# A change to a kernel

A Trainium2 kernel in raw Bass. Each change is traced through the code before it is run; then its result is given, and at the end why.

## The inputs

From the reference program:

~~~python
D_MODEL = 1024
BATCH = 1
SEQ = 512
DEPTH = 2
GRID_W = 64
CTX_LEN = 256
HEAD_DIM = 64
A_HEADS = 8
A_KV_HEADS = 2
C_HEADS = 8
C_KV_HEADS = 2
WINDOW = 128
BLOCK = 128
BRANCH_WIDTH = A_HEADS * HEAD_DIM
B_WIDTH = BRANCH_WIDTH
CONV_W = 3
N_BRANCH = 3
N_MOD = 6
ROPE_THETA = 10000.0
PEER_HEADS = 8
N_KEYS = 128
N_EXPERTS = N_KEYS * N_KEYS
PEER_TOPK = 16
PEER_QDIM = 256
PEER_BLOCK = 128
IN_COLS = (A_HEADS + 2 * A_KV_HEADS + C_HEADS + 2 * C_KV_HEADS) * HEAD_DIM + 3 * B_WIDTH + N_BRANCH * D_MODEL
DEEPNORM_ALPHA = (2 * DEPTH) ** 0.25
DEEPNORM_BETA = (8 * DEPTH) ** -0.25
LN_EPS = 1e-6
RMS_EPS = 1e-6
NEG_INF = -1e30
ATTN_SCALE = HEAD_DIM ** -0.5
kernel_name = 'hybrid_dit_gqa_conv_swa_peer'
_drawn_inputs = setup_inputs
def setup_inputs(seed: int = 0) -> dict:
    key = jax.random.key(seed)
    ks = jax.random.split(key, 21)
    L = DEPTH
    D = D_MODEL
    def nrm(k, shape, scale):
        return jax.random.normal(k, shape, jnp.float32) * scale
    return {
        'x': nrm(ks[0], (BATCH, SEQ, D), 1.0),
        'c': nrm(ks[1], (BATCH, D), 1.0),
        'ctx': nrm(ks[2], (BATCH, CTX_LEN, D), 1.0),
        'c_ctx': nrm(ks[3], (D,), 1.0),
        'w_mod': nrm(ks[4], (L, D, N_MOD * D), 0.5 * D ** -0.5),
        'b_mod': nrm(ks[5], (L, N_MOD * D), 0.02),
        'w_in': nrm(ks[6], (L, D, IN_COLS), D ** -0.5),
        'q_norm': 1.0 + nrm(ks[7], (L, HEAD_DIM), 0.02),
        'k_norm': 1.0 + nrm(ks[8], (L, HEAD_DIM), 0.02),
        'conv_w': nrm(ks[9], (L, CONV_W, B_WIDTH), CONV_W ** -0.5),
        'sink': nrm(ks[10], (L, C_HEADS), 0.5),
        'w_branch': nrm(ks[11], (L, N_BRANCH, BRANCH_WIDTH, D), DEEPNORM_BETA * BRANCH_WIDTH ** -0.5),
        'w_out': nrm(ks[12], (L, D, D), DEEPNORM_BETA * D ** -0.5),
        'ln1_g': 1.0 + nrm(ks[13], (L, D), 0.02),
        'ln1_b': nrm(ks[14], (L, D), 0.02),
        'w_pq': nrm(ks[15], (L, D, PEER_HEADS * PEER_QDIM), D ** -0.5),
        'sub_keys': nrm(ks[16], (L, PEER_HEADS, 2, N_KEYS, PEER_QDIM // 2), (PEER_QDIM // 2) ** -0.5),
        'u_tab': nrm(ks[17], (L, N_EXPERTS, D), D ** -0.5),
        'v_tab': nrm(ks[18], (L, N_EXPERTS, D), DEEPNORM_BETA * PEER_HEADS ** -0.5),
        'ln2_g': 1.0 + nrm(ks[19], (L, D), 0.02),
        'ln2_b': nrm(ks[20], (L, D), 0.02),
    }
def setup_inputs(seed=0):
    import zlib
    import numpy as np
    out = dict(_drawn_inputs(seed))
    spreads = {}
    factors = {'ctx': 8.0, 'c_ctx': 7.128, 'b_mod': 7.952, 'q_norm': 8.0, 'k_norm': 8.0, 'sink': 64.0}
    for name, (base, spread) in spreads.items():
        noise = np.random.default_rng([zlib.crc32(name.encode()), seed]).standard_normal(out[name].shape)
        drawn = base * np.exp(spread * noise) if base else spread * noise
        out[name] = __import__('jax').numpy.asarray(drawn.astype(out[name].dtype))
    for name, factor in factors.items():
        out[name] = (out[name] * factor).astype(out[name].dtype)
    return out
~~~

## The kernel

This version passes the check below. Parts that the changes do not touch are left out, as marked.

~~~python
from contextlib import ExitStack, contextmanager
import concourse.bass as bass
from concourse import mybir
P = 128
D = 1024
KD = D // P
LAYERS = 2
LAT, CTX = 4, 2
TILES = LAT + CTX
TOK = TILES * P
HD = 64
HEADS = 8
KV = 2
BW = HEADS * HD
BC = BW // P
QKV = 3 * BW
SCALE = HD ** -0.5
ALPHA = (2 * LAYERS) ** 0.25
# ... lines 19 to 24 stand in the diff
EXPERTS = NK * NK
UR, VR = 4, 8
GR = 4
GROUPS = TOPK // GR
# ... lines 29 to 33 left out
ds = bass.ds
class Chain:
# ... lines 36 to 40 left out
    def wait(self, alone=None):
        self.eng.wait_ge(self.sem, self.base + self.k)
        if alone is not None:
            self.eng.sem_inc(alone, 1)
    @contextmanager
    def loop(self, start, n, per):
        base, k = self.base, self.k
        with self.eng.Fori(start, start + n) as r:
            self.base, self.k = base + k + (r - start) * per, 0
            yield r
            assert self.k == per, ("increments of a round", self.k, "not", per)
        self.base, self.k = base, k + n * per
def hybrid_dit_peer(nc, x, ctx, cc, w_mod, b_mod, w_qkv, q_norm, k_norm, conv_w, sink, w_conv, w_gb,
                    w_out, ln1_g, ln1_b, w_pq, sub_keys, u_tab, v_tab, ln2_g, ln2_b, rope_c, rope_s,
                    out):
    with ExitStack() as stack:
        def sb(name, shape, dt=F32):
            return stack.enter_context(nc.sbuf_tensor(name, shape, dt))
        def sem(name):
            return stack.enter_context(nc.semaphore(name))
        x_all = sb("x_all", [P, TILES, D])
        ident = sb("ident", [P, P])
        zeros = sb("zeros", [P, P])
# ... lines 64 to 66 left out
        mask = sb("mask", [P, LAT, 2, P])
# ... lines 68 to 74 left out
        csilu = sb("csilu", [P, KD, 2])
# ... lines 76 to 87 left out
        def region(kb, *shape):
            n = 1
            for s in shape:
                n *= s
            a0 = int(kb * 256)
            assert a0 + n <= AK * 256, (kb, shape)
            v = arena[:, a0:a0 + n]
            if len(shape) == 2:
                return v.rearrange("p (a b) -> p a b", b=shape[1])
            if len(shape) == 3:
                return v.rearrange("p (a b c) -> p a b c", b=shape[1], c=shape[2])
            return v
        xT = region(0, KD, TOK)
        wqkv = region(24, KD, QKV)
# ... lines 102 to 113 left out
        rt = region(147, BW)
# ... lines 115 to 123 stand in the diff
        ysb = [region(92 + 2 * b, BW) for b in range(2)]
# ... lines 125 to 132 left out
        mT = region(96, KD, TOK)
        wout = region(120, KD, D)
# ... lines 135 to 148 stand in the diff
        sc = region(158, 2, P)
        sc2 = region(159, 2, P)
        cand = region(160, TOPK, TOPK)
        cand2 = region(161, TOPK, TOPK)
# ... lines 153 to 171 left out
        ps = stack.enter_context(nc.psum_tensor("ps", [P, 8 * BW], F32))
        def bank(b, lo=0, hi=BW):
            return ps[:, b * BW + lo:b * BW + hi]
        mods = nc.dram_tensor("mods", [LAYERS, 2, 6 * D], F32).ap()
        SH1, SC1, G1, SH2, SC2, G2 = range(6)
# ... lines 177 to 207 left out
        def give_credits(eng, who):
            for n in OWNER[who].split():
                if CREDIT[n]:
                    eng.sem_inc(s[n], CREDIT[n])
        def need(eng, name, n):
            eng.wait_ge(s[name], n + CREDIT.get(name, 0))
# ... lines 214 to 216 left out
        live = [TILES, LAT]
        block = stack.enter_context(nc.Block())
        @block.sync
        def _(sp):
# ... lines 221 to 250 stand in the diff
                        sp.dma_start(dst, src).then_inc(s["small_in"], 16)
# ... lines 252 to 258 stand in the diff
                        sp.wait_ge(s["cv_used"], 3 * BC * l + e - 3)
# ... lines 260 to 267 left out
                for j, src in enumerate((mod_row(l, 0, G1), mod_row(l, 1, G1), row_of(ln1_g[l:l + 1]), row_of(ln1_b[l:l + 1]))):
# ... lines 269 to 296 stand in the diff
            need(sp, "x_new", n_tiles[1] + LAT)
            sp.dma_start(out[0, (LAT - 1) * P:LAT * P, :], x_all[:, LAT - 1, :]).then_inc(s["x_out"], 16)
            sp.wait_ge(s["x_out"], 16 * LAT)
        @block.gpsimd
        def _(pool):
# ... lines 302 to 305 left out
            nc.gpsimd.memset(zeros[:], 0.0).then_inc(s["consts_made"], 1)
            nc.gpsimd.iota(iota16[:], [[1, TOPK]], base=0, channel_multiplier=0,
                           allow_small_or_imprecise_dtypes=True).then_inc(s["consts_made"], 1)
            nc.gpsimd.memset(mask[:], 0.0).then_inc(s["consts_made"], 1)
# ... lines 310 to 322 left out
            def head(i, i_idx, b):
                need(pool, "idx_done", i + 1)
                nc.gpsimd.tensor_copy(ist[b][:], idx[:, ds(i_idx * TOPK, TOPK)]).then_inc(s["idx_staged"], 1)
                pool.wait_ge(s["idx_staged"], i + 1)
                for q in range(GROUPS):
                    g = GROUPS * i + q
                    need(pool, "dots_done", UR * g)
                    pool.sem_inc(s["pool_turn"], 1)
                    for k in range(GR):
                        nc.gpsimd.indirect_dma_start(
                            ur[:, k, :], None, u_rows,
                            bass.IndirectOffsetOnAxis(ap=ist[b][:, q * GR + k:q * GR + k + 1], axis=0)
                        ).then_inc(u_in[k], 16)
                    need(pool, "v_used", g - 1)
                    pool.sem_inc(s["pool_turn"], 1)
                    for k in range(GR):
                        nc.gpsimd.indirect_dma_start(
                            vr[:, GR * (q % 2) + k, :], None, v_rows,
                            bass.IndirectOffsetOnAxis(ap=ist[b][:, q * GR + k:q * GR + k + 1], axis=0)
                        ).then_inc(v_in[GR * (q % 2) + k], 16)
# ... lines 343 to 348 left out
        def _(pe):
            give_credits(pe, "pe")
            pe.wait_ge(s["ident_made"], 2)
# ... lines 352 to 367 stand in the diff
                    pe.wait_ge(s["xm_done"], i + 1)
# ... lines 369 to 373 left out
                    pe.wait_ge(s["wqkv_in"], 16 * (l + 1))
# ... lines 375 to 390 left out
            def attend(u, t, branch, lat, yt_before):
                kT, v = (kTa, va) if branch == 0 else (kTc, vc)
                local = lat and branch == 1
                def scores(h):
                    hh = HEADS * u + h
# ... lines 396 to 403 left out
                    else:
                        if lat:
                            mm(bank(o, P, BW), q, kT[:, g, ds(t * P, 3 * P)])
# ... lines 407 to 415 stand in the diff
                    for j in range(first, TILES):
# ... lines 417 to 422 stand in the diff
                        need(pe, "y_done", u)
                    for j in range(first, TILES):
                        if branch == 0:
                            vj = v[:, j, g * HD:(g + 1) * HD]
                        elif j < 4:
                            vj = v[:, ds(t + (j - 1), 1), g * HD:(g + 1) * HD].rearrange("p o d -> p (o d)")
                        else:
                            vj = v[:, j + 2, g * HD:(g + 1) * HD]
# ... lines 431 to 443 stand in the diff
                for k in range(BC):
                    m = nc.tensor.transpose(bank(7, k * P, (k + 1) * P), ysb[branch][:, k * P:(k + 1) * P], ident[:])
# ... lines 446 to 460 left out
            def convolution(l):
                for c in range(BC):
                    if c or l:
                        need(pe, "cv_done", BC * l + c)
                    for j, name in enumerate(("xb_mm", "gc_mm", "gb_mm")):
# ... lines 466 to 470 left out
                        pe.sem_inc(s["cv_used"], 1)
            def merge(l):
                need(pe, "cv_done", BC * (l + 1))
                pe.wait_ge(s["yb_done"], BC * (l + 1))
                with pe.Fori(0, 4) as r:
                    for e6 in range(6):
# ... lines 477 to 480 left out
                        over_tokens(l, 4 * b, lambda k: gbw[b][:, k, :], xT, KD).then_inc(s["g_mm"], 1)
                        over_tokens(l, 4 * b + 2, lambda k: gbw[b][:, KD + k, :], yT[i], BC).then_inc(s["b_mm"], 1)
            def project_out(l):
                pe.wait_ge(s["mT_done"], 24 * (l + 1))
                pe.wait_ge(s["wout_in"], 16 * (l + 1))
                for t in range(live[l]):
                    need(pe, "y_read", n_tiles[l] + t - 1)
# ... lines 488 to 492 left out
            def turn_h(n):
                need(pe, "hn_done", n + 1)
                need(pe, "hT_done", n)
# ... lines 496 to 502 stand in the diff
                    for k in range(GR):
                        slot = GR * (q % 2) + k
                        pe.wait_ge(v_in[slot], 16 * (2 * i + q // 2 + 1))
                        pe.wait_ge(s["diag_done"], GR * g + k + 1)
                        mm(bank(0), dg[:, slot, :], vr[:, slot, 0:BW], False, True)
# ... lines 508 to 529 stand in the diff
                        m = mm(bank(7, k * P, (k + 1) * P), qT_sb[:, k, :],
# ... lines 531 to 560 stand in the diff
                    project(l, 0, LAT, True)
                    project(l, LAT, CTX, False)
# ... lines 563 to 568 left out
        def _(act):
            give_credits(act, "act")
            def copy(o, i, name):
                nc.scalar.copy(o, i).then_inc(s[name], 1)
# ... lines 573 to 602 left out
            def attend(u, t, branch, lat, l, yt_before):
                first = 0 if lat and branch == 0 else 1 if lat else 4
# ... lines 605 to 611 left out
                def evacuate(h):
                    hh = HEADS * u + h
# ... lines 614 to 650 left out
            def std(n):
                act.wait_ge(s["var_done"], n + 1)
                nc.scalar.activation(sd[:, 1:2], sd[:, 0:1], ACT.Sqrt).then_inc(s["std_done"], 1)
            def copy_hT(n):
# ... lines 655 to 661 stand in the diff
                    need(act, "dots_done", GR * (g + 1))
# ... lines 663 to 669 left out
                                             scale=coef[:, q % 2, k:k + 1]).then_inc(s["diag_done"], 1)
# ... lines 671 to 693 stand in the diff
                if route:
# ... lines 695 to 702 stand in the diff
                n0 = n_tiles[l]
# ... lines 704 to 714 stand in the diff
                    project(l, 0, TILES, True)
# ... lines 716 to 725 left out
        def _(dve):
            v = nc.vector
            give_credits(dve, "dve")
            ch = Chain(dve, s["v_chain"])
# ... lines 730 to 744 stand in the diff
                c = ropec[:, ds(t, 1), :].to_broadcast([P, n, HD])
# ... lines 746 to 755 left out
            def norm(q, n, at, g):
# ... lines 757 to 767 left out
            def project(l, lo, n, with_q, per):
                with ch.loop(lo, n, per) as t:
                    i = TILES * l + t
                    need(dve, "xt_mm", i)
                    xt = x_all[:, ds(t, 1), :].rearrange("p o d -> p (o d)")
# ... lines 773 to 884 left out
            def convolution(l):
# ... lines 886 to 889 left out
                for c in range(BC):
# ... lines 891 to 905 left out
                    v.tensor_tensor(yT[1][:, c, 0:w], ycv[:, 0:w], ps[:, 4 * BW:4 * BW + w], ALU.mult).then_inc(s["cv_done"], 1)
                    need(dve, "cv_done", BC * l + c + 1)
                    dve.sem_inc(s["yb_done"], 1)
            def merge(l, per):
                w = width[l]
                with ch.loop(0, 4, per) as r:
                    for e6 in range(6):
# ... lines 913 to 918 left out
                        if i == 0:
                            v.tensor_tensor(o, sg[b][:, 0:w], branch, ALU.mult).then_inc(s["m_evac"], 1)
                            need(dve, "m_evac", e + 1)
                            dve.sem_inc(s["mT_done"], 1)
                        else:
                            v.tensor_tensor(mtmp[:, 0:w], sg[b][:, 0:w], branch, ALU.mult).then_inc(s["m_evac"], 1)
# ... lines 925 to 933 stand in the diff
                    ch.inc(v.bn_stats(stats[:, half, :], xt[:, half * BW:(half + 1) * BW]))
                ch.wait(s["v_turn"])
# ... lines 936 to 941 stand in the diff
                ch.inc(v.tensor_scalar(xt, xt, mv[:, 0:1], rstd[:, 15:16], ALU.subtract, ALU.mult))
# ... lines 943 to 950 stand in the diff
                with ch.loop(0, live[l] // 2, per) as r:
# ... lines 952 to 972 stand in the diff
                    g = GROUPS * i + q
                    for k in range(GR):
                        dve.wait_ge(u_in[k], 16 * (g + 1))
                        v.tensor_tensor_reduce(ur[:, k, :], ur[:, k, :], h_cur, 1.0, 0.0, ALU.mult, ALU.add,
                                               dots[:, q % 2, k:k + 1]).then_inc(s["dots_done"], 1)
                def coefficients(q):
                    g = GROUPS * i + q
                    dve.wait_ge(s["gelu_done"], g + 1)
# ... lines 981 to 993 stand in the diff
                    ch.inc(v.max(v16[:, p, 0:8], sc[:, p, :]))
                ch.wait(s["v_turn"])
# ... lines 996 to 1009 stand in the diff
                ch.inc(v.tensor_tensor(cand, first, second, ALU.add))
                ch.wait(s["v_turn"])
                flat = cand.rearrange("p a b -> p (a b)")
                flat2 = cand2.rearrange("p a b -> p (a b)")
                ch.inc(v.max(top[:, 0:8], flat))
                ch.inc(v.tensor_copy(i16f[:], i16[:]))
                ch.wait(s["v_turn"])
# ... lines 1017 to 1019 left out
                ch.wait(s["v_turn"])
# ... lines 1021 to 1032 stand in the diff
                ch.wait()
# ... lines 1034 to 1046 left out
                ch.wait()
# ... lines 1048 to 1086 stand in the diff
                if l == 0:
# ... lines 1088 to 1093 stand in the diff
                else:
# ... lines 1095 to 1116 left out
def kernel(x, c, ctx, c_ctx, w_mod, b_mod, w_in, q_norm, k_norm, conv_w, sink, w_branch, w_out, ln1_g, ln1_b,
# ... lines 1118 to 1124 left out
    L = LAYERS
    w_in = np.asarray(w_in)
# ... lines 1127 to 1133 stand in the diff
    cv = w_in[..., QKV:QKV + 3 * BW].reshape(L, KD, P, 3, BC, P)[:, :, :, [0, 2, 1]]
    a["w_conv"] = cv.transpose(0, 4, 3, 2, 1, 5).reshape(L, 3 * BC, P, KD, P)
    gate = w_in[..., QKV + 3 * BW:].reshape(L, KD, P, 3, KD, P).transpose(0, 4, 3, 2, 1, 5)
# ... lines 1137 to 1152 left out
~~~

## The check

Each version is built for the chip and then run in the instruction-level simulator with its race detector on. The run must end, and the outputs must be finite and agree with the reference within bounds. A version can fail by a data race, a semaphore race, a deadlock, NaN or inf, wrong values, a read of memory that it has not written, or a refusal by the build. The simulator fills memory that was never written with NaN and refuses most reads of bytes that still belong to an earlier tile. The race detector takes semaphore waits and drains, with what follows from them, as order. Queue order serves between TensorE's matmuls and transposes, except in the row-tile case below; on another engine it does not order a compute instruction's write after an earlier compute instruction's read, whatever the distance. It also counts as data races, when nothing orders them, two engines on one PSUM bank and 32-partition quadrant, reads included; two matmuls from different row tiles of one tiling mode into one bank and quadrant; and two Pool instructions in which different Q7 cores both read or both write the same 16 partitions, the cores being counted from each operand's start partition. A wait on an engine's compute instruction covers its earlier compute instructions. Most reads of SBUF or PSUM bytes last written under another tensor's name are refused, padding included.

## Change 1, to the kernel above

~~~diff
--- before.py
+++ after.py
@@ -19,6 +19,8 @@
 EPS = 1e-6
 NEG = -1e30
 LOWEST = -3.4e38
+MB = 384
+MODS = 6 * D // MB
 PH = 8
 TOPK = 16
 NK = 128
@@ -115,9 +117,9 @@
         rq_a = region(149, BW)
         rq_c = region(151, BW)
         rk = region(153, BW)
-        wmod = [region(96 + 16 * b, KD, BW) for b in range(2)]
-        modrow = region(141, 2, BW)[0:2]
-        brow = region(145, 2, BW)[0:2]
+        wmod = [region(12 * b, KD, MB) for b in range(2)]
+        modrow = region(158, 2, MB)[0:2]
+        brow = region(161, 2, MB)[0:2]
         qz = [region(72 + 4 * b, HEADS, P) for b in range(2)]
         pr = [region(80 + 3 * b, TILES * P) for b in range(2)]
         pts = [region(86 + 3 * b, TILES, P) for b in range(2)]
@@ -135,14 +137,14 @@
         rows2 = region(154, 4, D)
         lt = region(72, D)
         wpq = region(0, KD, 2 * PH * P)
-        ur = region(64, UR, D)
-        vr = region(80, VR, D)
-        prow = region(112, 3, D)
-        ln2 = region(124, 2, D)
-        keys = region(132, 2 * PH, P)
-        hn = region(140, D)
-        hT = region(144, KD, P)
-        fx = region(148, D)
+        keys = region(64, 2 * PH, P)
+        fx = region(72, D)
+        prow = region(76, 3, D)
+        ln2 = region(88, 2, D)
+        ur = region(96, UR, D)
+        vr = region(112, VR, D)
+        hn = region(144, D)
+        hT = region(148, KD, P)
         dg = region(152, VR, P)
         q_sb = region(156, 2, P)
         qT_sb = region(157, 2, P)
@@ -221,30 +223,40 @@
             sp.dma_start(ccol[:], cc).then_inc(s["c_in"], 16)
             give_credits(sp, "sp")
             def modulation(l):
-                with sp.Fori(0, 6) as r:
+                def load(e, b):
+                    need(sp, "mod_mm", MODS * l + e - 1)
+                    need(sp, "mod_done", MODS * l + e - 1)
+                    sp.dma_start(wmod[b], w_mod[l, ds(e, 1)].rearrange("o p k n -> p (o k) n")
+                                 ).then_inc(s[f"wmod_in{b}"], 16)
+                    sp.dma_start(brow[:, b, :], b_mod[l:l + 1, ds(e * MB, MB)].partition_broadcast(2)[:, 0, :]
+                                 ).then_inc(s[f"bmod_in{b}"], 16)
+                def store(e, b):
+                    need(sp, "mod_done", MODS * l + e + 1)
+                    sp.dma_start(mods[l, :, ds(e * MB, MB)], modrow[:, b, :]).then_inc(s[f"mod_out{b}"], 16)
+                for b in range(2):
+                    load(b, b)
+                with sp.Fori(1, MODS // 2) as r:
                     for b in range(2):
-                        need(sp, "mod_mm", 12 * l + 2 * r + b - 1)
-                        need(sp, "mod_done", 12 * l + 2 * r + b - 1)
-                        sp.dma_start(wmod[b], w_mod[l, ds(2 * r + b, 1)].rearrange("o p k n -> p (o k) n")
-                                     ).then_inc(s[f"wmod_in{b}"], 16)
-                        sp.dma_start(brow[:, b, :], b_mod[l:l + 1, ds((2 * r + b) * BW, BW)].partition_broadcast(2)
-                                     ).then_inc(s[f"bmod_in{b}"], 16)
-                        if b == 1:
-                            for c in range(2):
-                                need(sp, "mod_done", 12 * l + 2 * r + c + 1)
-                                sp.dma_start(mods[l, :, ds((2 * r + c) * BW, BW)], modrow[:, c, :]
-                                             ).then_inc(s[f"mod_out{c}"], 16)
+                        load(2 * r + b, b)
+                        store(2 * r + (b - 2), b)
                 for b in range(2):
-                    need(sp, f"mod_out{b}", 16 * 6 * (l + 1))
+                    store(MODS - 2 + b, b)
+                for b in range(2):
+                    need(sp, f"mod_out{b}", 8 * MODS * (l + 1))
+            def mod_rows(l):
                 for kind in range(2):
                     for j, which in enumerate((SC1, SH1)):
                         sp.dma_start(rows1[:, 2 * kind + j, :], mod_row(l, kind, which)[:, 0, :]
                                      ).then_inc(s["rows1_in"], 16)
             def mixer(l):
                 if l == 1:
+                    need(sp, "sc_mm", PH * TILES)
+                    need(sp, "gate_done", PH * TILES)
+                    modulation(l)
+                    sp.dma_start(wqkv, w_qkv[l]).then_inc(s["wqkv_in"], 16)
                     need(sp, "x_new", TILES)
-                sp.dma_start(wqkv, w_qkv[l]).then_inc(s["wqkv_in"], 16)
-                if l == 0:
+                    mod_rows(l)
+                else:
                     sp.dma_start(x_all[:, 0:LAT, :], x.rearrange("o (t p) d -> p (o t) d", p=P)).then_inc(s["x_in"], 16)
                     sp.dma_start(x_all[:, LAT:TILES, :], ctx.rearrange("o (t p) d -> p (o t) d", p=P)).then_inc(s["x_in"], 16)
                     for dst, src in ((ropec[:], rope_c), (ropes[:], rope_s), (convw[:], conv_w)):
@@ -252,7 +264,9 @@
                     for dst, src in ((qn, q_norm), (kn, k_norm), (sinks, sink)):
                         for ll in range(LAYERS):
                             sp.dma_start(dst[:, ll, :], row_of(src[ll:ll + 1, :])[:, 0, :]).then_inc(s["small_in"], 16)
-                modulation(l)
+                    modulation(l)
+                    mod_rows(l)
+                    sp.dma_start(wqkv, w_qkv[l]).then_inc(s["wqkv_in"], 16)
                 need(sp, "yT_done", n_att[l] + 2 * live[l])
                 for e in range(3 * BC):
                     if e >= 4:
@@ -269,28 +283,36 @@
                     sp.dma_start(rows2[:, j, :], src[:, 0, :]).then_inc(s["rows2_in"], 16)
             def peer(l):
                 n0 = n_tiles[l]
-                sp.wait_ge(s["x_mid"], n0 + live[l])
+                sp.wait_ge(s["mT_done"], 24 * (l + 1))
                 sp.dma_start(prow[:, 0, :], mod_row(l, 0, SC2)[:, 0, :]).then_inc(s["prow_in"], 16)
                 sp.dma_start(prow[:, 1, :], mod_row(l, 0, SH2)[:, 0, :]).then_inc(s["prow_in"], 16)
                 sp.dma_start(wpq, w_pq[l]).then_inc(s["wpq_in"], 16)
                 sp.dma_start(keys, sub_keys[l]).then_inc(s["keys_in"], 16)
                 for j, src in enumerate((ln2_g, ln2_b)):
                     sp.dma_start(ln2[:, j, :], row_of(src[l:l + 1])[:, 0, :]).then_inc(s["ln2_in"], 16)
+                def next_rows(t):
+                    need(sp, "hn_done", n0 + t)
+                    for j, which in enumerate((SC2, SH2)):
+                        sp.dma_start(prow[:, j, :], mods[l, ds(t // LAT, 1), which * D:(which + 1) * D].partition_broadcast(P)[:, 0, :]
+                                     ).then_inc(s["prow_in"], 16)
                 def g2_row(t):
-                    need(sp, "x_new", n0 + t)
+                    need(sp, "f_read", n0 + t)
                     sp.dma_start(prow[:, 2, :], mods[l, ds(t // LAT, 1), G2 * D:(G2 + 1) * D].partition_broadcast(P)[:, 0, :]
                                  ).then_inc(s["g2_in"], 16)
-                with sp.Fori(0, live[l] - 1) as t:
+                def store(t):
+                    need(sp, "x_new", n0 + t + 1)
+                    sp.dma_start(out[0, ds(t * P, P), :], x_all[:, ds(t, 1), :].rearrange("p o d -> p (o d)")
+                                 ).then_inc(s["x_out"], 16)
+                next_rows(1)
+                g2_row(0)
+                with sp.Fori(1, live[l] - 1) as t:
+                    next_rows(t + 1)
                     g2_row(t)
-                    need(sp, "hn_done", n0 + t + 1)
-                    for j, which in enumerate((SC2, SH2)):
-                        sp.dma_start(prow[:, j, :], mods[l, ds((t + 1) // LAT, 1), which * D:(which + 1) * D].partition_broadcast(P)[:, 0, :]
-                                     ).then_inc(s["prow_in"], 16)
                     if l == 1:
-                        need(sp, "x_new", n0 + t + 1)
-                        sp.dma_start(out[0, ds(t * P, P), :], x_all[:, ds(t, 1), :].rearrange("p o d -> p (o d)")
-                                     ).then_inc(s["x_out"], 16)
+                        store(t - 1)
                 g2_row(live[l] - 1)
+                if l == 1:
+                    store(LAT - 2)
             for l in range(LAYERS):
                 mixer(l)
                 peer(l)
@@ -352,16 +374,17 @@
             pe.wait_ge(s["consts_made"], 3 + 2 * LAT)
             def mm(o, lhsT, rhs, first=True, last=True):
                 return nc.tensor.matmul(o, lhsT, rhs, start=first, stop=last, skip_group_check=True)
+            def mod_block(l, r, b):
+                pe.wait_ge(s[f"wmod_in{b}"], 16 * (MODS // 2 * l + r + 1))
+                need(pe, "mod_done", MODS * l + 2 * r + b - 1)
+                for k in range(KD):
+                    m = mm(bank(6 + b)[0:2, 0:MB], csilu[:, k, :], wmod[b][:, k, :], k == 0, k == KD - 1)
+                m.then_inc(s["mod_mm"], 1)
             def modulation(l):
-                if l == 0:
-                    pe.wait_ge(s["c_silu"], 1)
-                with pe.Fori(0, 6) as r:
+                pe.wait_ge(s["c_silu"], 1)
+                with pe.Fori(0, MODS // 2) as r:
                     for b in range(2):
-                        pe.wait_ge(s[f"wmod_in{b}"], 16 * (6 * l + r + 1))
-                        need(pe, "mod_done", 12 * l + 2 * r + b - 1)
-                        for k in range(KD):
-                            m = mm(bank(b)[0:2, :], csilu[:, k, :], wmod[b][:, k, :], k == 0, k == KD - 1)
-                        m.then_inc(s["mod_mm"], 1)
+                        mod_block(l, r, b)
             def project(l, lo, n, with_q):
                 with pe.Fori(lo, lo + n) as t:
                     i = TILES * l + t
@@ -407,9 +430,8 @@
                         m = mm(bank(o + 1, 0, 2 * P), q, kT[:, g, 6 * P:8 * P])
                     m.then_inc(s["s_mm"], 1)
                 first = 0 if lat and branch == 0 else 1 if lat else 4
-                def values(h):
+                def turn_p(h):
                     hh = HEADS * u + h
-                    g = h // (HEADS // KV)
                     need(pe, "p_done", hh + 1)
                     need(pe, "pta_done", hh)
                     need(pe, "ptb_done", hh)
@@ -417,6 +439,9 @@
                         m = nc.tensor.transpose(bank(4 + j // 4, (j % 4) * P, (j % 4 + 1) * P),
                                                 pr[h % 2][:, j * P:(j + 1) * P], ident[:])
                     m.then_inc(s["pt_mm"], 1)
+                def values(h):
+                    hh = HEADS * u + h
+                    g = h // (HEADS // KV)
                     need(pe, "pta_done", hh + 1)
                     need(pe, "ptb_done", hh + 1)
                     if h == 0:
@@ -431,13 +456,15 @@
                         m = mm(bank(6, h * HD, (h + 1) * HD), pts[h % 2][:, j, :], vj, j == first, j == TILES - 1)
                     m.then_inc(s["pv_mm"], 1)
                 pe.wait_ge(s["qz_done"], u + 1)
-                for h in range(HEADS + 1):
+                for h in range(HEADS + 2):
                     if h < HEADS:
                         scores(h)
                     if h == 2 and yt_before:
                         turn_y(u - 1, 1 - branch)
-                    if h >= 1:
-                        values(h - 1)
+                    if h >= 2:
+                        values(h - 2)
+                    if 1 <= h <= HEADS:
+                        turn_p(h - 1)
             def turn_y(u, branch):
                 need(pe, "y_done", u + 1)
                 need(pe, "yT_done", u)
@@ -496,7 +523,7 @@
                 for k in range(KD):
                     m = nc.tensor.transpose(bank(4, k * P, (k + 1) * P), hn[:, k * P:(k + 1) * P], ident[:])
                 m.then_inc(s["ht_mm"], 1)
-            def head(i, h, gather, route):
+            def head(i, h, gather, route, begins=None, mod=False):
                 j = i + PH if gather else i
                 def sum_group(q):
                     g = GROUPS * i + q
@@ -508,22 +535,18 @@
                         m = mm(bank(1), dg[:, slot, :], vr[:, slot, BW:D], False, True)
                     m.then_inc(s["v_used"], 1)
                 if route:
+                    if begins is not None:
+                        turn_h(begins + 1)
                     need(pe, "hT_done", (j // PH) + 1)
                     need(pe, "q_copied", j)
                     for k in range(KD):
                         m = mm(bank(6, 0, 2 * P), hT[:, k, :], wpq[:, k, ds(h * (2 * P), 2 * P)], k == 0, k == KD - 1)
                     m.then_inc(s["q_mm"], 1)
-                if gather:
-                    sum_group(0)
-                if route:
                     need(pe, "q_copied", j + 1)
                     need(pe, "qT_copied", j)
                     for k in range(2):
                         m = nc.tensor.transpose(bank(6, (2 + k) * P, (3 + k) * P), q_sb[:, k, :], ident[:])
                     m.then_inc(s["qT_mm"], 1)
-                if gather:
-                    sum_group(1)
-                if route:
                     need(pe, "qT_copied", j + 1)
                     need(pe, "sc_copied", j)
                     for k in range(2):
@@ -531,30 +554,39 @@
                                keys[:, ds(2 * h + k, 1), :].rearrange("p o n -> p (o n)"))
                     m.then_inc(s["sc_mm"], 1)
                 if gather:
-                    sum_group(2)
-                    sum_group(3)
-            def heads(n, gather, route):
-                with pe.Fori(0, PH // 2) as r:
+                    if begins is not None:
+                        clear_sum(begins)
+                    for q in range(GROUPS):
+                        sum_group(q)
+                        if mod and q % 2:
+                            mod_block(1, h, q // 2)
+            def heads(n, gather, route, mod=False):
+                first = 0
+                if gather:
+                    first = 1
                     for b in range(2):
-                        head(PH * n + 2 * r + b, 2 * r + b, gather, route)
+                        head(PH * n + b, b, gather, route, n if b == 0 else None, mod)
+                with pe.Fori(first, PH // 2) as r:
+                    for b in range(2):
+                        head(PH * n + 2 * r + b, 2 * r + b, gather, route, None, mod)
             def clear_sum(n):
                 need(pe, "f_read", n)
                 for b in range(2):
-                    mm(bank(b), zeros[:], wpq[:, 0, 0:BW], True, False)
+                    mm(bank(b), zeros[:], mask[:, 0:2, :, :].rearrange("p a b c -> p (a b c)"), True, False)
             def peer(l):
                 n0 = n_tiles[l]
                 pe.wait_ge(s["wpq_in"], 16 * (l + 1))
                 pe.wait_ge(s["keys_in"], 16 * (l + 1))
                 turn_h(n0)
                 heads(n0, False, True)
-                with pe.Fori(0, live[l] - 1) as t:
-                    clear_sum(n0 + t)
-                    turn_h(n0 + t + 1)
+                heads(n0, True, True)
+                with pe.Fori(1, live[l] - 1) as t:
                     heads(n0 + t, True, True)
-                clear_sum(n0 + live[l] - 1)
-                heads(n0 + live[l] - 1, True, False)
+                if l == 0:
+                    need(pe, "sc_copied", PH * TILES)
+                heads(n0 + live[l] - 1, True, False, l == 0)
+            modulation(0)
             for l in range(LAYERS):
-                modulation(l)
                 if l == 0:
                     project(l, 0, TILES, True)
                 else:
@@ -655,7 +687,7 @@
                 need(act, "ht_mm", n + 1)
                 need(act, "q_mm", PH * n)
                 copy(hT.rearrange("p a b -> p (a b)"), ps[:, 4 * BW:6 * BW], "hT_done")
-            def head(i, gather, route):
+            def head(i, gather, route, begins=None, norm=None):
                 j = i + PH if gather else i
                 def gelu(q):
                     g = GROUPS * i + q
@@ -671,23 +703,23 @@
                 if gather:
                     gelu(0)
                 if route:
+                    if begins is not None:
+                        copy_hT(begins + 1)
                     need(act, "q_mm", j + 1)
                     copy(q_sb.rearrange("p a b -> p (a b)"), bank(6, 0, 2 * P), "q_copied")
+                    need(act, "qT_mm", j + 1)
+                    need(act, "sc_mm", j)
+                    copy(qT_sb.rearrange("p a b -> p (a b)"), bank(6, 2 * P, 4 * P), "qT_copied")
+                    need(act, "sc_mm", j + 1)
+                    need(act, "top_done", j)
+                    copy(sc.rearrange("p a b -> p (a b)"), bank(7, 0, 2 * P), "sc_copied")
                 if gather:
                     gelu(1)
                     diagonals(0)
-                if route:
-                    need(act, "qT_mm", j + 1)
-                    need(act, "sc_mm", j)
-                    copy(qT_sb.rearrange("p a b -> p (a b)"), bank(6, 2 * P, 4 * P), "qT_copied")
-                if gather:
+                    if norm is not None:
+                        std(norm)
                     gelu(2)
                     diagonals(1)
-                if route:
-                    need(act, "sc_mm", j + 1)
-                    need(act, "gate_done", j)
-                    copy(sc.rearrange("p a b -> p (a b)"), bank(7, 0, 2 * P), "sc_copied")
-                if gather:
                     gelu(3)
                     diagonals(2)
                     diagonals(3)
@@ -695,8 +727,13 @@
                     need(act, "top_done", j + 1)
                     nc.scalar.activation(te[:], top[:], ACT.Exp, bias=ntop[:], accum_out=tsum[:, 0:1]
                                          ).then_inc(s["exp_done"], 1)
-            def heads(n, gather, route):
-                with act.Fori(0, PH // 2) as r:
+            def heads(n, gather, route, norm=None):
+                first = 0
+                if gather:
+                    first = 1
+                    for b in range(2):
+                        head(PH * n + b, gather, route, *((n, norm) if b == 0 else ()))
+                with act.Fori(first, PH // 2) as r:
                     for b in range(2):
                         head(PH * n + 2 * r + b, gather, route)
             def peer(l):
@@ -704,11 +741,10 @@
                 norm0 = 2 * n0 + live[l]
                 copy_hT(n0)
                 heads(n0, False, True)
-                with act.Fori(0, live[l] - 1) as t:
-                    copy_hT(n0 + t + 1)
-                    heads(n0 + t, True, True)
-                    std(norm0 + t)
-                heads(n0 + live[l] - 1, True, False)
+                heads(n0, True, True)
+                with act.Fori(1, live[l] - 1) as t:
+                    heads(n0 + t, True, True, norm0 + t - 1)
+                heads(n0 + live[l] - 1, True, False, norm0 + live[l] - 2)
                 std(norm0 + live[l] - 1)
             for l in range(LAYERS):
                 if l == 0:
@@ -730,15 +766,12 @@
             dve.wait_ge(s["c_sig"], 1)
             dve.wait_ge(s["consts_made"], 3 + 2 * LAT)
             v.tensor_tensor(csilu[:], csig[:], ccol[:], ALU.mult).then_inc(s["c_silu"], 1)
-            def modulation(l):
-                with dve.Fori(0, 6) as r:
-                    for b in range(2):
-                        e = 12 * l + 2 * r + b
-                        need(dve, "mod_mm", e + 1)
-                        dve.wait_ge(s[f"bmod_in{b}"], 16 * (6 * l + r + 1))
-                        need(dve, f"mod_out{b}", 16 * (6 * l + r))
-                        v.tensor_tensor(modrow[:, b, :], bank(b)[0:2, :], brow[:, b, :], ALU.add
-                                        ).then_inc(s["mod_done"], 1)
+            def mod_block(l, r, b):
+                need(dve, "mod_mm", MODS * l + 2 * r + b + 1)
+                dve.wait_ge(s[f"bmod_in{b}"], 16 * (MODS // 2 * l + r + 1))
+                need(dve, f"mod_out{b}", 16 * (MODS // 2 * l + r))
+                v.tensor_tensor(modrow[:, b, :], bank(6 + b)[0:2, 0:MB], brow[:, b, :], ALU.add
+                                ).then_inc(s["mod_done"], 1)
             def rope(o, q, t, n, dup):
                 q4 = q.rearrange("p (h f) -> p h f", f=HD)
                 r4 = rt[:, 0:n * HD].rearrange("p (h f) -> p h f", f=HD)
@@ -925,9 +958,10 @@
                             need(dve, "m_evac", e + 1)
                             v.tensor_tensor(o, o, mtmp[:, 0:w], ALU.add).then_inc(s["mT_done"], 1)
                             dve.wait_ge(s["mT_done"], e + 1)
-            def residual_norm(n, xt, y, gate, gamma, beta, tmp, read, done):
-                v.tensor_tensor(tmp, y, gate, ALU.mult).then_inc(s[read[0]], 1)
-                need(dve, *read)
+            def norm_read(y, gate, tmp, name, count):
+                v.tensor_tensor(tmp, y, gate, ALU.mult).then_inc(s[name], 1)
+                need(dve, name, count)
+            def norm_stats(xt, tmp):
                 ch.inc(v.scalar_tensor_tensor(out=xt, in0=xt, scalar=ALPHA, in1=tmp, op0=ALU.mult, op1=ALU.add))
                 ch.wait(s["v_turn"])
                 for half in range(2):
@@ -936,6 +970,7 @@
                 ch.inc(v.bn_aggr(mv[:], stats[:].rearrange("p a b -> p (a b)")))
                 ch.wait()
                 v.tensor_scalar(sd[:, 0:1], mv[:, 1:2], 1.0, EPS, ALU.mult, ALU.add).then_inc(s["var_done"], 1)
+            def norm_apply(n, xt, gamma, beta, name, count):
                 dve.wait_ge(s["std_done"], n + 1)
                 ch.inc(v.reciprocal(rstd[:, 15:16], sd[:, 1:2]))
                 ch.wait()
@@ -943,8 +978,8 @@
                 ch.wait()
                 ch.inc(v.tensor_tensor(xt, xt, gamma, ALU.mult))
                 ch.wait()
-                v.tensor_tensor(xt, xt, beta, ALU.add).then_inc(s[done[0]], 1)
-                need(dve, *done)
+                v.tensor_tensor(xt, xt, beta, ALU.add).then_inc(s[name], 1)
+                need(dve, name, count)
             def out_norm(l, per):
                 n0 = n_tiles[l]
                 dve.wait_ge(s["rows2_in"], 64 * (l + 1))
@@ -952,21 +987,22 @@
                     for b in range(2):
                         t = 2 * r + b
                         dve.wait_ge(s["y_mm"], n0 + t + 1)
-                        residual_norm(2 * n0 + t, x_all[:, ds(t, 1), :].rearrange("p o d -> p (o d)"),
-                                      ps[:, 2 * b * BW:2 * (b + 1) * BW],
-                                      rows2[:, ds(t // LAT, 1), :].rearrange("p o d -> p (o d)"), rows2[:, 2, :], rows2[:, 3, :],
-                                      lt, ("y_read", n0 + t + 1), ("x_mid", n0 + t + 1))
+                        xt = x_all[:, ds(t, 1), :].rearrange("p o d -> p (o d)")
+                        norm_read(ps[:, 2 * b * BW:2 * (b + 1) * BW],
+                                  rows2[:, ds(t // LAT, 1), :].rearrange("p o d -> p (o d)"), lt, "y_read", n0 + t + 1)
+                        norm_stats(xt, lt)
+                        norm_apply(2 * n0 + t, xt, rows2[:, 2, :], rows2[:, 3, :], "x_mid", n0 + t + 1)
             def next_h(n, t):
                 dve.wait_ge(s["prow_in"], 32 * (n + 1))
                 need(dve, "ht_mm", n)
-                xt = x_all[:, ds(t, 1), :].rearrange("p o d -> p (o d)") if not isinstance(t, int) else x_all[:, t, :]
+                xt = tile_of(t)
                 ch.inc(v.scalar_tensor_tensor(out=hn, in0=prow[:, 0, :], scalar=1.0, in1=xt, op0=ALU.add, op1=ALU.mult))
                 ch.wait()
                 v.tensor_tensor(hn, hn, prow[:, 1, :], ALU.add).then_inc(s["hn_done"], 1)
                 need(dve, "hn_done", n + 1)
                 dve.sem_inc(s["v_turn"], 1)
             h_cur = ps[:, 2 * BW:4 * BW]
-            def head(i, at, gather, route, l):
+            def head(i, at, gather, route, l, begins=None, norm=None, mod=None):
                 j = i + PH if gather else i
                 at_j = at + PH if gather else at
                 def group_dots(q):
@@ -981,13 +1017,38 @@
                     v.tensor_tensor(coef[:, q % 2, :], gl[:, q % 2, :], gates[:, ds(at * TOPK + q * GR, GR)], ALU.mult
                                     ).then_inc(s["coef_done"], 1)
                 if gather:
-                    for q in range(GROUPS):
-                        group_dots(q)
-                        if q:
-                            coefficients(q - 1)
-                if not route:
-                    coefficients(GROUPS - 1)
-                    return
+                    group_dots(0)
+                    if begins is not None:
+                        n, t = begins
+                        if norm is not None:
+                            ends_read(n - 1, l)
+                        if route:
+                            next_h(n + 1, t + 1)
+                    group_dots(1)
+                    coefficients(0)
+                    if norm is not None:
+                        norm_stats(tile_of(t - 1), fx)
+                if route:
+                    highest_of_keys(j, gather)
+                if gather:
+                    group_dots(2)
+                    coefficients(1)
+                    if norm is not None:
+                        norm_apply(norm, tile_of(t - 1), ln2[:, 0, :], ln2[:, 1, :], "x_new", n)
+                    if mod is not None:
+                        mod_block(1, mod, 0)
+                if route:
+                    highest_of_sums(j)
+                if gather:
+                    group_dots(3)
+                    coefficients(2)
+                    if mod is not None:
+                        mod_block(1, mod, 1)
+                    if not route:
+                        coefficients(3)
+                if route:
+                    experts(j, at_j, l, (lambda: coefficients(3)) if gather else None)
+            def highest_of_keys(j, gather):
                 need(dve, "sc_copied", j + 1)
                 dve.sem_inc(s["v_turn"], 1)
                 for p in range(2):
@@ -996,14 +1057,14 @@
                 for p in range(2):
                     ch.inc(v.max_index(i16[:, p, 0:8], v16[:, p, 0:8], sc[:, p, :]))
                     ch.inc(v.match_replace(sc2[:, p, :], v16[:, p, 0:8], sc[:, p, :], LOWEST))
-                if gather:
-                    coefficients(GROUPS - 1)
                 ch.wait(s["v_turn"])
                 for p in range(2):
                     ch.inc(v.max(v16[:, p, 8:16], sc2[:, p, :]))
                 ch.wait(s["v_turn"])
                 for p in range(2):
                     ch.inc(v.max_index(i16[:, p, 8:16], v16[:, p, 8:16], sc2[:, p, :]))
+                ch.wait()
+            def highest_of_sums(j):
                 wide = lambda a, b: a.to_broadcast([P, TOPK, TOPK])
                 first = v16[:, 0, :].rearrange("p (a o) -> p a o", o=1).to_broadcast([P, TOPK, TOPK])
                 second = v16[:, 1, :].rearrange("p (o a) -> p o a", o=1).to_broadcast([P, TOPK, TOPK])
@@ -1021,12 +1082,16 @@
                 v.max(top[:, 8:16], flat2).then_inc(s["top_done"], 1)
                 need(dve, "top_done", j + 1)
                 dve.sem_inc(s["v_turn"], 1)
+            def experts(j, at_j, l, between):
+                flat2 = cand2.rearrange("p a b -> p (a b)")
                 ch.inc(v.max_index(pos[:, 8:16], top[:, 8:16], flat2))
                 ch.wait()
                 ch.inc(v.tensor_scalar(ab[:, 0, :], pos[:], 4, None, ALU.logical_shift_right))
                 ch.inc(v.tensor_scalar(ab[:, 1, :], pos[:], TOPK - 1, None, ALU.bitwise_and))
                 ch.wait()
                 ch.inc(v.tensor_copy(abf[:], ab[:]))
+                if between is not None:
+                    between()
                 ch.wait()
                 ch.inc(v.tensor_tensor(eq, abf[:].rearrange("p a (k o) -> p (a k) o", o=1).to_broadcast([P, 2 * TOPK, TOPK]),
                                        iota16[:].rearrange("p (o k) -> p o k", o=1).to_broadcast([P, 2 * TOPK, TOPK]), ALU.is_equal))
@@ -1048,39 +1113,49 @@
                 v.tensor_scalar(gates[:, ds(at_j * TOPK, TOPK)], te[:], tsum[:, 1:2], None, ALU.mult
                                 ).then_inc(s["gate_done"], 1)
                 need(dve, "gate_done", j + 1)
-            def heads(n, t, gather, route, l):
-                per = 2 * R_CHAIN if route else 0
-                with ch.loop(0, PH // 2, per) as r:
+            def heads(n, t, gather, route, l, norm=None, mod=False):
+                first = 0
+                if gather:
+                    first = 1
                     for b in range(2):
-                        head(PH * n + 2 * r + b, PH * t + 2 * r + b, gather, route, l)
+                        head(PH * n + b, PH * t + b, gather, route, l, (n, t) if b == 0 else None,
+                             norm if b == 0 else None, b if mod else None)
+                dve.sem_inc(s["v_turn"], 1)
+                with ch.loop(first, PH // 2 - first, 2 * R_CHAIN if route else 0) as r:
+                    for b in range(2):
+                        head(PH * n + 2 * r + b, PH * t + 2 * r + b, gather, route, l, mod=2 * r + b if mod else None)
             R_CHAIN = 26
-            def tile_begins(n):
+            def tile_of(t):
+                return x_all[:, ds(t, 1), :].rearrange("p o d -> p (o d)")
+            def tile_begins():
                 ch.inc(v.tensor_copy(h_cur, hn))
                 ch.wait()
-            def tile_ends(n, t, l, norm0):
+            def ends_read(n, l):
                 need(dve, "v_used", GROUPS * PH * (n + 1))
                 dve.wait_ge(s["g2_in"], 16 * (n + 1))
-                dve.wait_ge(s["ln2_in"], 32 * (l + 1))
-                xt = x_all[:, ds(t, 1), :].rearrange("p o d -> p (o d)") if not isinstance(t, int) else x_all[:, t, :]
-                residual_norm(norm0 + t, xt, ps[:, 0:D], prow[:, 2, :], ln2[:, 0, :], ln2[:, 1, :], fx,
-                              ("f_read", n + 1), ("x_new", n + 1))
+                norm_read(ps[:, 0:D], prow[:, 2, :], fx, "f_read", n + 1)
             def peer(l, per):
                 n0 = n_tiles[l]
                 norm0 = 2 * n0 + live[l]
+                dve.wait_ge(s["ln2_in"], 32 * (l + 1))
                 next_h(n0, 0)
                 heads(n0, 0, False, True, l)
-                with ch.loop(0, live[l] - 1, per) as t:
-                    tile_begins(n0 + t)
-                    next_h(n0 + t + 1, t + 1)
-                    heads(n0 + t, t, True, True, l)
-                    tile_ends(n0 + t, t, l, norm0)
+                tile_begins()
+                heads(n0, 0, True, True, l)
+                with ch.loop(1, live[l] - 2, per) as t:
+                    tile_begins()
+                    heads(n0 + t, t, True, True, l, norm0 + t - 1)
                 t = live[l] - 1
-                tile_begins(n0 + t)
-                heads(n0 + t, t, True, False, l)
-                tile_ends(n0 + t, t, l, norm0)
+                tile_begins()
+                heads(n0 + t, t, True, False, l, norm0 + t - 1, l == 0)
+                ends_read(n0 + t, l)
+                norm_stats(tile_of(t), fx)
+                norm_apply(norm0 + t, tile_of(t), ln2[:, 0, :], ln2[:, 1, :], "x_new", n0 + t + 1)
             for l in range(LAYERS):
-                modulation(l)
-                need(dve, "mod_mm", 12 * (l + 1))
+                if l == 0:
+                    with dve.Fori(0, MODS // 2) as r:
+                        for b in range(2):
+                            mod_block(l, r, b)
                 for b in (0, 5):
                     ch.inc(v.memset(kTc[:, :, b * P:(b + 1) * P], 0.0))
                     ch.inc(v.memset(vc[:, b, :], 0.0))
@@ -1088,6 +1163,7 @@
                     dve.wait_ge(s["x_in"], 32)
                     dve.wait_ge(s["small_in"], 16 * 9)
                 ch.wait()
+                need(dve, "mod_mm", MODS * (l + 1))
                 dve.wait_ge(s["rows1_in"], 64 * (l + 1))
                 if l == 0:
                     project(l, 0, TILES, True, 27)
@@ -1127,7 +1203,7 @@
     rows_first = lambda w, k: w.reshape(L, k, P, -1).transpose(0, 2, 1, 3)
     cc = np.stack([np.asarray(c)[0], np.asarray(c_ctx)])
     a["cc"] = cc.reshape(2, KD, P).transpose(2, 1, 0)
-    a["w_mod"] = np.asarray(w_mod).reshape(L, KD, P, 12, BW).transpose(0, 3, 2, 1, 4)
+    a["w_mod"] = np.asarray(w_mod).reshape(L, KD, P, MODS, MB).transpose(0, 3, 2, 1, 4)
     kc = QKV - 2 * P
     a["w_qkv"] = rows_first(np.concatenate([w_in[..., 0:BW], w_in[..., BW:BW + 2 * P], w_in[..., kc:QKV],
                                             w_in[..., BW + 2 * P:kc]], -1), KD)
~~~

### Trace

1. The hunks in order:
   - Constants: MB=384, MODS=16.
   - Arena: wmod, modrow and brow move; so do keys, fx, prow, ln2, ur, vr, hn and hT.
   - Sync: modulation becomes load/store; layer 1's modulation and wqkv load precede x_new; peer's first loads wait mT_done; next_rows, g2_row and store are reordered.
   - PE: mod_block on banks 6 and 7; attention split into turn_p and values; routing precedes the sums; clear_sum reads mask; layer 1's modulation sits inside the last tile's heads.
   - Act: the sc copy waits top_done; copy_hT and std move inside heads.
   - Vector: mod_block; residual_norm split in three; head reordered; the previous tile's norm moves into the next tile's first head.
   - Host: w_mod is reshaped to MODS blocks of MB.

2. Arena. wpq is 16384 floats, 0..64 KiB; keys 64..72; fx 72..76; prow 76..88; ln2 88..96; ur 96..112; vr 112..144; hn 144..148; hT 148..152; dg 152..156. None overlap. wmod is 2 x 12 KiB, 0..24; wqkv 24..72; modrow 158..161; brow 161..164. mT (96..120) and wout (120..152) meet ur, vr, hn and hT. Those are first written behind the end of `out_norm`, which waits y_mm. Early keys, prow and ln2 touch neither mT, wout nor lt (72..76). `sp.wait_ge(s["mT_done"], 24 * (l + 1))` follows merge's last reads. Closed.

3. Does layer 1's early modulation overwrite live bytes? wmod and wqkv overlay wpq and keys; sync waits sc_mm 48, PE's last routing read. modrow and brow overlay sc, sc2, cand, cand2 and what follows; gate_done 48 follows those reads. The old clear_sum read wpq, but the new one reads `mask[:, 0:2, :, :]`, 2 x 2 x 128 = 512 finite columns against zeros, written before consts_made. Closed by these waits.

4. Sync modulation counts, l=0. load(0), load(1); trip r=1 loads 2 (mod_done 1), stores 0 (mod_done 1), loads 3, stores 1. Vector's block 2 needs mod_out0 at 16, from store(0). In trip r=7, loads 14 and 15 need mod_done 13 and 14. Stores 14 and 15 end it, so each mod_out is 8 x 16 = 128, equal to `8 * MODS`. One transfer per semaphore is outstanding. Closed.

5. Attention. h=1: scores(1), turn_p(0). h=2: scores(2), values(0), turn_p(1). h=8: values(6), turn_p(7). h=9: values(7). Every turn precedes its values, and turn_p(h) waits for pta_done and ptb_done of the previous head.

6. Row loads in peer, l=0. next_rows(1) waits hn_done 1; g2_row(0) waits f_read 0. Trip t=1: next_rows(2) waits hn_done 2, made in tile 0's first head; g2_row(1) waits f_read 1, made in tile 1's first head with g2_in 16 already issued. Tile 1's next_h needs prow_in 96, issued before g2_row(1). For l=1, stores 0 and 1 come in trips 1 and 2, store(2) after, tile 3 at the end: 4 x 16. Closed.

7. Does the Vector chain assertion still hold? Old tile: 1 + 1 + 8 x 26 + 7 = 217. New: 1 (tile_begins) + 2 x 26 + 1 (next_h) + 4 (norm_stats) + 3 (norm_apply) + 3 x 52 = 217. The unrouted loop has per 0 and no chain increments. The assertion holds.

8. Norm inside head 0, tile 1. Vector: dots 0, ends_read (v_used 32, supplied by tile 0), next_h(2), dots 1, coefficients(0), norm_stats. Act: gelu 0, routing copies, gelu 1, diagonals 0, std. Vector's norm_apply follows coefficients(1), whose gelu(1) precedes std. PE's clear_sum waits f_read 1, given by ends_read. No cycle for routed heads. There coefficients(3) runs in `experts` through `between()`, after top_done, and act's diagonals(3) precedes its exp.

9. sc release: top_done j follows all sc reads of head j-1, so copying earlier than gate_done is safe. The helper `wide` is defined in highest_of_sums, and whether hidden lines of experts use it cannot be told.

10. The last tile of layer 0 has route False and mod True. PE's head runs
   `for q in range(GROUPS): sum_group(q)` and `if mod and q % 2: mod_block(1, h, q // 2)`.
   For h=0: sums 0 and 1, block 16 (b=0), sums 2 and 3, block 17 (b=1).
   Vector's head runs dots 0, dots 1, coefficients(0), dots 2, coefficients(1), `mod_block(1, mod, 0)`, dots 3, coefficients(2), `mod_block(1, mod, 1)`, and only then `if not route: coefficients(3)`.

11. Can block b=0 complete? Vector waits mod_mm 17. PE reaches it after sum_group(1), which needs diagonals 0 and 1, hence coefficients(0) and (1). Both are already issued. Act supplies std(norm) after diagonals(0), and norm_stats has run. Sync's load of block 16 needs only the step 3 waits, all met once routing of tile 5 is over. PE delivers, and Vector passes.

12. Can block b=1 complete? Vector waits at `need(dve, "mod_mm", MODS * l + 2 * r + b + 1)` = 18 plus credit. PE increments to 18 only after sum_group(3). That group waits `pe.wait_ge(s["diag_done"], GR * g + k + 1)`: tile 5, head 0, i=40, g=163, so 653 to 656. Those increments come from act's diagonals(3), which use `scale=coef[:, q % 2, k:k + 1]` and need coefficients(3) from Vector. The wait on coef_done is in left-out lines, but coef for group 3 is produced nowhere else. Coefficients(3) stands behind the blocked mod_block on Vector's own stream.

13. Does anything break the cycle? In routed heads mod is false, so coefficients(3) is free. Here route is false and nothing else computes group 3. The credit on mod_mm is added to both sides of the need, so it gives no slack. Diagonals of groups 0 to 2 end at diag_done 652. The cycle is Vector on mod_mm 18, PE on diag_done 653, act on group 3's coefficients, Vector.

14. Forecast: the moved regions, the early wqkv load and the norm split look ordered. The circular wait in layer 0's last tile, first head, occurs on every schedule, and nothing found earlier comes before it. The run should stop there.

Verdict before the run: it deadlocks (chance of passing: 4 in 100).

### Result

The version deadlocked.

~~~text
DeadlockException: Deadlock detected!
simulate(): machine quiescent with 13 timeline(s) still parked — deadlock:
  Core 0: DVE waits for PE, PE waits for ACT, ACT waits for DVE.
  The program has branches, so an instruction said to be still to come may never run.
  Core 0: DVE is stuck at I-12554 (EventSemaphore, just before kernel.py:773): mod_mm (Sem112) is 19 and must be >= 20. PE I-4100 (Matmult, kernel.py:376) would add 1, but comes 19 instructions after I-4077, where PE is stuck; 6 more instructions would add to it.
  Core 0: PE is stuck at I-4077 (Matmult, kernel.py:376): diag_done (Sem199) is 652 and must be >= 653. ACT I-8439 (Activation, kernel.py:701) would add 1, but comes 1 instruction after I-8438, where ACT is stuck; 243 more instructions would add to it.
  Core 0: ACT is stuck at I-8438 (EventSemaphore, just before kernel.py:701): coef_done (Sem198) is 163 and must be >= 164. DVE I-12557 (TensorTensor, kernel.py:1017) would add 1, but comes 2 instructions after I-12554, where DVE is stuck; 60 more instructions would add to it.
  Core 0: SP is stuck at I-288 (EventSemaphore, just before kernel.py:229): mod_mm (Sem112) is 19 and must be >= 20. PE I-4100 (Matmult, kernel.py:376) would add 1, but comes 19 instructions after I-4077, where PE is stuck; 6 more instructions would add to it.
  Core 0: PL is stuck at I-681 (EventSemaphore, just before kernel.py:354): dots_done (Sem196) is 660 and must be >= 664. DVE I-16611 (ISA, kernel.py:1012) would add 1, but comes 4 in
~~~

## Trying a fix

Steps 12 and 13 found this cycle: DVE at mod_mm 19 of 20, PE at diag_done 652 of 653, ACT at coef_done 163 of 164. SP's mod_mm wait only follows. Group 3's coefficients must precede the second mod_block; reordering Vector keeps PE's interleaving. The PL line is cut.

~~~diff
--- before.py
+++ after.py
@@ -1043,8 +1043,8 @@
                     group_dots(3)
                     coefficients(2)
+                    if not route:
+                        coefficients(3)
                     if mod is not None:
                         mod_block(1, mod, 1)
-                    if not route:
-                        coefficients(3)
                 if route:
                     experts(j, at_j, l, (lambda: coefficients(3)) if gather else None)
~~~

Vector now issues coefficients(3) before it waits for the second block, so act can make diagonals(3) and PE can finish sum_group(3). The first block needs only diagonals(1), whose gelu(2) depends on dots already issued. No count changes, and the wait on gelu(3) still covers diagonals(1), which read the same coef half. The remaining risk is a race in layer 1's overlaid regions or early loads, which the deadlock could have hidden. Chance of passing: 77 in 100.

The patched version passed the check.

The run confirms that with group 3's coefficients ahead of the second block the interleaving ends and passes; it was not run on a chip. This cures the fault, and Vector's second addition now stands behind `coefficients(3)`. "Group 3's coefficients must precede the second mod_block" is too strong: PE could issue that block before `sum_group(3)`. "The first block needs only diagonals(1)" is false: `mod_block` also waits for wmod_in and mod_done.

## Why change 1 failed

Each engine issues in order, so waits in a circle, each of which can be met only by work behind the next, never end. That rule comes from the code and the message. The Trainium skill's page on debugging hangs lists an unsatisfiable set of semaphore waits as a cause of a kernel hang, so a chip would hang too (not run). The earlier passing kernel ran the whole modulation as a separate phase.

The trace in hindsight. The forecast was right, and step 12 decided it. The message confirms act's coef_done wait, which that step had to leave to left-out lines.

Step 11 is false in "needs only the step 3 waits". `load` for block 16 also needs mod_mm and mod_done 15 (16·1+0−1), and sync reaches it only after `g2_row(live[l] - 1)`, which needs f_read 5. Vector gives that in the last tile's `ends_read`, after dots 0, so the conclusion survives. The mod_mm count less its credit of 2 is 17, so block 16 did complete.

Step 9's doubt about `wide` is settled: the version built, and the patched version, which leaves it alone, passed.

To carry over. When work of another phase is interleaved into a loop shared by several engines, compare its place in each engine's order for every variant of the loop, such as one that moves a producer to the end, here `if not route: coefficients(3)`, and check that no engine waits for a block placed behind a group whose input it has not yet issued.
